# A change to a kernel

A Trainium2 kernel in raw Bass. Each change is traced through the code before it is run; then its result is given, and at the end why.

## The inputs

From the reference program:

~~~python
D_MODEL = 1024
BATCH = 1
SEQ = 512
DEPTH = 2
N_MIXERS = 2
N_HYENA = (DEPTH + 1) // 2
N_RWKV = DEPTH // 2
RMS_EPS = 1e-6
HY_ORDER = 2
HY_N_PROJ = HY_ORDER + 1
HY_SHORT_CONV = 3
HY_EMB = 33
HY_BANDS = (HY_EMB - 1) // 2
HY_FILTER_WIDTH = 64
HY_DECAY_TARGET = 1e-2
HY_FAST_DECAY_PCT = 0.3
HY_SLOW_DECAY_PCT = 1.5
RW_HEAD = 64
RW_HEADS = D_MODEL // RW_HEAD
RW_DECAY_LORA = 64
RW_ICLR_LORA = 64
RW_VRES_LORA = 32
RW_GATE_LORA = 128
RW_GN_EPS = RW_HEAD * 1e-5
RW_N_LERP = 6
D_FF = ((8 * D_MODEL // 3 + 255) // 256) * 256
FFN_CONV = 3
_first_inputs = first_inputs
_narrow_inputs = first_inputs
DEPTH_2 = 1
MLA_HEADS = 4
QK_NOPE_DIM = 64
QK_ROPE_DIM = 32
V_HEAD_DIM = 64
Q_RANK = D_MODEL // 4
KV_RANK = D_MODEL // 8
ROPE_BASE = 10000.0
Q_BLOCK = 128
SG_GROUPS = 4
SG_WIDTH = D_MODEL // 4
SG_CHUNK = 128
CONV_WIDTH = D_MODEL // 4
CONV_K = 3
POOL_WINDOWS = (2, 4, 8, 16)
POOL_WIDTH = D_MODEL // 4
POOL_GROUP = POOL_WIDTH // 4
N_BRANCH = 4
EPS = 1e-6
N_MOD = 6
def setup_inputs(seed=0):
    out = dict(first_inputs(seed))
    for name, value in second_inputs(seed + 1).items():
        if name != "x":
            out[name + "_2"] = value
    for name, value in third_inputs(seed + 2).items():
        if name != "x":
            out[name + "_3"] = value
    return out
def setup_inputs(seed=0):
    import zlib
    import numpy as np
    out = dict(_drawn_inputs(seed))
    spreads = {}
    factors = {'gate_b_2': 3.44,
     'b_dw_3': 5.614,
     'g_conv_ln_3': 3.853,
     'b_conv_ln_3': 3.636,
     'g_out_attn_3': 3.644,
     'g_out_conv_3': 3.742,
     'g_norm2_3': 2.696}
    for name, (base, spread) in spreads.items():
        noise = np.random.default_rng([zlib.crc32(name.encode()), seed]).standard_normal(out[name].shape)
        drawn = base * np.exp(spread * noise) if base else spread * noise
        out[name] = jnp.asarray(drawn.astype(out[name].dtype))
    for name, factor in factors.items():
        out[name] = (out[name] * factor).astype(out[name].dtype)
    return out
~~~

## The kernel

This version passes the check below. Parts that the changes do not touch are left out, as marked.

~~~python
from contextlib import ExitStack, nullcontext
import numpy as np
import concourse.bass as bass
from concourse import mybir
F32 = mybir.dt.float32
F32R = mybir.dt.float32r
I32 = mybir.dt.int32
ACT = mybir.ActivationFunctionType
ALU = mybir.AluOpType
AX = mybir.AxisListType
P = 128
S = 512
D = 1024
DT = D // P
# ... lines 15 to 17 left out
RING = 4
AHEAD = 3
SLAB = 1024
# ... lines 21 to 29 left out
HY_EMB, HY_W = 33, 64
# ... lines 31 to 61 left out
STREAM = [
# ... lines 63 to 66 left out
    ("up1", 2 * F1T, 1, 2 * F1T), ("down1", 8, 3, 24),
    ("in2", 16, 1, 16), ("gate2a", 16, 1, 16), ("br2_2", 8, 0, 2), ("br2_3", 8, 0, 2), ("gate2b", 16, 1, 16),
    ("br2_0", 8, 0, 2), ("br2_1", 8, 0, 2), ("out2", 8, 1, 8),
    ("ff1a_2", F2T // 2, 1, F2T // 2), ("ff2a_2", 8, 2, 16), ("ff1b_2", F2T // 2, 1, F2T // 2), ("ff2b_2", 8, 2, 16),
    ("in3a", 7, 1, 7), ("in3b", 14, 1, 14), ("v3", 4, 0, 4), ("out3", 8, 1, 8),
# ... lines 72 to 78 stand in the diff
        self.name, self.tiles, self.per_tile, self.slabs = name, tiles, per_tile, slabs
        self.slab0, self.tile0, self.shared0 = slab0, tile0, shared0
        self.split0 = self.run_end = None
STAGE = {}
NSLAB = _tile = _shared = 0
for _name, _n, _s, _all in STREAM:
    STAGE[_name] = Stage(_name, _n, _s, _all, NSLAB, _tile, _shared)
# ... lines 86 to 89 left out
for _run in SPLIT:
    for _name in _run:
        STAGE[_name].split0, STAGE[_name].run_end = _split, STAGE[_run[-1]].slab0 + STAGE[_run[-1]].slabs
        _split += STAGE[_name].slabs
# ... lines 94 to 117 left out
class Tile:
    def __init__(self, st, j, it, body):
        self.st, self.j, self.it, self.body = st, j, it, body
        self.idx = j if it is None else it * body + j
        self.bank = (st.tile0 + j) % BANKS
    def ready(self):
        v = self.st.slab0 + (self.j + 1) * self.st.per_tile
# ... lines 125 to 128 left out
def loop_tiles(eng, st, steps=None, body=8):
    full = st.tiles // body if st.per_tile and st.tiles >= 2 * body else 0
    peel = st.tiles - full * body if full else 0
    for j in range(peel):
        yield Tile(st, j, None, body)
    if full:
        if steps:
            steps.restart()
        with eng.Fori(0, full) as it:
            for j in range(peel, peel + body):
                yield Tile(st, j, it, body)
            if steps:
                steps.restart()
    else:
        for j in range(st.tiles):
            yield Tile(st, j, None, body)
def build(nc, d, out):
    ctx = ExitStack()
    with ctx:
# ... lines 148 to 154 left out
        with nc.sbuf_tensor("w_high", [P, RING, SLAB], F32R) as w_high:
            pass
        scratch = sb("scratch", [P, RING, SLAB])
        def in_arena(*tensors):
            with ExitStack() as place:
                return [place.enter_context(nc.sbuf_tensor(n, [P, tiles, S], F32R)) for n, tiles in tensors]
# ... lines 161 to 167 left out
        _, H3_high, _, H3_low = in_arena(("gap4", 21), ("in3_high", DT), ("gap7", 24), ("in3_low", DT))
        _, mask2, _, sel3, _, mask3 = in_arena(("gap9", 30), ("mask2", 1), ("gap10", 4), ("sel3", 3), ("gap11", 10), ("mask3", 1))
        EYE, CAUSAL, CHUNKED = slice(0, P), slice(P, 2 * P), slice(2 * P, 2 * P + 64)
# ... lines 171 to 173 left out
        arena = sb("arena", [P, NT, S])
        with nc.sbuf_tensor("w_low", [P, RING, SLAB], F32R) as w_low:
            pass
        ring = sb("ring", [P, RING, SLAB])
        X = sb("X", [P, DT, S])
        with nc.sbuf_tensor("h_low", [P, DT, S], F32R) as h_low:
            pass
        H = sb("H", [P, DT, S])
# ... lines 182 to 184 left out
        gp = ctx.enter_context(nc.psum_tensor("gp", [P, BANKS, S], F32))
# ... lines 186 to 188 left out
        def const(name, lo=0, hi=None):
            w = dict(CONSTS)[name]
            return cst[:, COFF[name] + lo:COFF[name] + (w if hi is None else hi)]
        ident, ones, bones = const("ident"), const("ones"), const("bones")
        landed = [sem(f"landed{i}") for i in range(RING)]
        slab_done = sem("slab_done")
# ... lines 195 to 206 left out
        def slab_wait(pe, slab, it=None, per_it=0):
            v = 16 * (slab // RING + 1)
            pe.wait_ge(landed[slab % RING], v if it is None else it * (16 * per_it // RING) + v)
        def bank_wait(pe, t):
            if t.it is not None or t.st.tile0 + t.j >= BANKS:
                pe.wait_ge(drained[t.bank], t.bank_uses())
        def stream_pe(pe, name, rhs, ksizes=None, width=P, before=None, body=8):
            st = STAGE[name]
            kt = ksizes or [DT] * st.per_tile
            for t in loop_tiles(pe, st, None, body):
                if before:
                    before(t)
                bank_wait(pe, t)
                k = 0
                for s, n in enumerate(kt):
                    slab = st.slab0 + t.j * st.per_tile + s
                    slab_wait(pe, slab, t.it, t.body * st.per_tile)
                    for i in range(n):
                        last = nc.tensor.matmul(gp[0:width, t.bank, :], ring[:, slab % RING, i * P:i * P + width],
                                                rhs(k, t), start=(k == 0), stop=(k == sum(kt) - 1))
                        k += 1
                    last.then_inc(slab_done, 1)
        high_ready, low_ready = sem("high_ready"), sem("low_ready")
        def split_act(act, slab, st, it=None, per_it=0):
            v = 16 * (slab // RING + 1)
            act.wait_ge(landed[slab % RING], v if it is None else it * (16 * per_it // RING) + v)
            nc.scalar.activation(w_high[:, slab % RING, :], ring[:, slab % RING, :], ACT.Copy).then_inc(high_ready, 1)
        def split_first_act(act, name, lo=0, hi=AHEAD):
            st = STAGE[name]
            for s in range(lo, hi):
                split_act(act, st.slab0 + s, st)
        def split_ahead_act(act, t):
            st, per = t.st, t.st.per_tile
            for s in range(per):
                slab = st.slab0 + t.j * per + s
                if t.it is None and slab + AHEAD >= st.run_end:
                    continue
                split_act(act, slab + AHEAD, st, t.it, t.body * per)
# ... lines 245 to 247 left out
        def split_pool(pool, g, run, lo=0, hi=None):
            st = STAGE[run[0]]
            n = (sum(STAGE[name].slabs for name in run) if hi is None else hi) - lo
            slab0, split0, body = st.slab0 + lo, st.split0 + lo, 8
            def low(slab, count):
                pool.wait_ge(high_ready, count)
                nc.gpsimd.tensor_tensor(w_low[:, slab % RING, :], ring[:, slab % RING, :], w_high[:, slab % RING, :],
                                        ALU.subtract).then_inc(low_ready, 1)
            if n >= body:
                with pool.Fori(0, n // body) as it:
                    for j in range(body):
                        low(slab0 + j, it * body + (split0 + j + 1))
            for j in range(n // body * body, n):
                low(slab0 + j, split0 + j + 1)
        def split_pe(pe, name, high, low, ksizes=None, before=None, body=8, beside=None, between=None, opening=0):
            st = STAGE[name]
            kt = ksizes or [DT] * st.per_tile
            def low_wait(t, s):
                j = t.j * st.per_tile + s
                pe.wait_ge(low_ready, st.split0 + j + 1 if t.it is None else
                           t.it * (t.body * st.per_tile) + (st.split0 + j + 1))
            def passes(t, s, i, k):
                if between:
                    between(t.j, k)
                slab, w = st.slab0 + t.j * st.per_tile + s, slice(i * P, (i + 1) * P)
                for q, (wt, x) in enumerate(((w_high, high), (w_high, low), (w_low, high))):
                    last = nc.tensor.matmul(gp[:, t.bank, :], wt[:, slab % RING, w], x(k), start=(k == 0 and q == 0),
                                            stop=(k == sum(kt) - 1 and q == 2))
                return last
            def opened(tiles):
                for k in range(DT):
                    before(k)
                    for t in tiles:
                        if k == 0:
                            bank_wait(pe, t)
                            low_wait(t, 0)
                        last = passes(t, 0, k, k)
                        if k == DT - 1:
                            last.then_inc(slab_done, 1)
            if opening:
                opened([Tile(st, j, None, body) for j in range(opening)])
            for t in loop_tiles(pe, st, None, body):
# ... lines 290 to 293 left out
                bank_wait(pe, t)
                k = 0
                for s, n in enumerate(kt):
# ... lines 297 to 302 left out
                    last.then_inc(slab_done, 1)
# ... lines 304 to 306 left out
        def high_act(act, a, high, shift=None, keep=False):
            for k in range(DT):
# ... lines 309 to 311 left out
                if keep:
                    a(nc.scalar.activation(H[:, k, :], H[:, k, :], ACT.Identity, bias=bias))
                if bias is None or keep:
                    nc.scalar.activation(high(k), H[:, k, :], ACT.Copy).then_inc(h_high, 1)
                else:
                    nc.scalar.activation(high(k), H[:, k, :], ACT.Identity, bias=bias).then_inc(h_high, 1)
        def split_h_dve(dve, v, high, low, make, shift=None):
            def lower(k):
                dve.wait_ge(h_high, n_dve.high + k + 1)
                if shift is None:
                    nc.vector.tensor_tensor(low(k), H[:, k, :], high(k).bitcast(F32), ALU.subtract).then_inc(h_ready, 1)
                else:
                    nc.vector.scalar_tensor_tensor(out=low(k), in0=H[:, k, :], scalar=pcol("b_ada3", shift * DT + k),
# ... lines 325 to 334 left out
        def split_norm_dve(dve, v, gain, parts, g0=0):
# ... lines 336 to 338 left out
            split_h_dve(dve, v, tiles_of(parts), tiles_of(parts, DT), lambda k: nc.vector.scalar_tensor_tensor(
                out=H[:, k, :], in0=X[:, k, :], scalar=pcol(gain, g0 + k), in1=root[:], op0=ALU.mult, op1=ALU.mult))
# ... lines 341 to 376 left out
        def inverse_root(act, a, scale, eps, bank=0, into=None):
# ... lines 378 to 397 left out
        def consume_wait(eng, t):
            st = t.st
            if st.per_tile:
                eng.wait_ge(slab_done, t.ready())
            elif t.j < st.tiles - 1:
                eng.wait_ge(shared_done, st.shared0 + t.j + 1)
            else:
                eng.wait_ge(slab_done, st.slab0 + st.slabs)
        def shared_tile_done(t, last):
            if t.j < t.st.tiles - 1:
                last.then_inc(shared_done, 1)
# ... lines 409 to 535 left out
        u_ready, ut_psum, ut_ready = sem("u_ready"), sem("ut_psum"), sem("ut_ready")
# ... lines 537 to 550 left out
        def kdft_wait(eng, n):
            if n % 2:
                eng.wait_ge(slab_done, STAGE["hy_kdft"].slab0 + n // 2 + 1)
            else:
                eng.wait_ge(dft_ready, n // 2 + 1)
        def udft_wait(eng, n):
            if n % 4 == 3:
                eng.wait_ge(slab_done, STAGE["hy_udft"].slab0 + n // 4 + 1)
            else:
                eng.wait_ge(dft_ready, 2 + n // 4 * 3 + n % 4 + 1)
        def hyena_pe(pe):
            split_x = h_parts_before(pe)
            def beside(j):
# ... lines 564 to 566 left out
                if 3 <= j <= 5:
# ... lines 568 to 572 left out
                    rows = HY_EMB if i == 0 else HY_W
# ... lines 574 to 601 left out
            for j in range(2):
                slot = (st.slab0 + j) % RING
                slab_wait(pe, st.slab0 + j)
                for c in range(2):
# ... lines 606 to 616 left out
                    last.then_inc(slab_done if c else dft_ready, 1)
            st = STAGE["hy_udft"]
            for j in range(4):
                slot = (st.slab0 + j // 2) % RING
                slab_wait(pe, st.slab0 + j // 2)
                for c in range(2):
# ... lines 623 to 628 left out
                    for q in range(2):
                        for tk in range(2):
                            lo = (j % 2) * 512 + (2 * q + tk) * P
# ... lines 632 to 634 left out
                    last.then_inc(slab_done if n % 4 == 3 else dft_ready, 1)
            st = STAGE["hy_idft"]
            for s in range(2):
                slab_wait(pe, st.slab0 + s)
            pe.wait_ge(spec_read, K_READ + 8)
            for t in loop_tiles(pe, st):
                bank_wait(pe, t)
                for s, base in enumerate((hYR, hYI)):
# ... lines 643 to 649 left out
                    if t.j == st.tiles - 1:
                        last.then_inc(slab_done, 1)
# ... lines 652 to 726 left out
        def hyena_dve(dve, v):
# ... lines 728 to 777 left out
            for n in range(4):
                j, c = n // 2, n % 2
                ps = (aux, gp)[c]
                for q, base in enumerate((hKR, hKI)):
# ... lines 782 to 784 left out
                    lo = arena[:, base + 2 * (j + 2) + c, :]
# ... lines 786 to 839 left out
        ADA_HEAD, ADA_LOOP = 4, 20
# ... lines 841 to 958 left out
        HEADS = (LO, HI)
# ... lines 960 to 1020 left out
        def quarter_mm(out, lhsT, rhs, rows, cols, start=True):
# ... lines 1022 to 1024 left out
        def rwkv_pe(pe):
# ... lines 1026 to 1035 left out
            for t in loop_tiles(pe, st):
                bank_wait(pe, t)
                slab_wait(pe, st.slab0 + t.j)
# ... lines 1039 to 1042 left out
                last.then_inc(slab_done, 1)
# ... lines 1044 to 1058 left out
            def values(p, bank):
                for j in range(NCH // 2):
                    last = nc.tensor.transpose(bank[:, j * P:(j + 1) * P], arena[:, wV + p, j * P:(j + 1) * P], ident)
                last.then_inc(rw_vtok, 1)
# ... lines 1063 to 1068 left out
            for name in ("rw_a2", "rw_w2"):
                st = STAGE[name]
                slab_wait(pe, st.slab0)
                slot = st.slab0 % RING
                for t in loop_tiles(pe, st):
                    bank_wait(pe, t)
# ... lines 1075 to 1079 left out
                    if t.j == st.tiles - 1:
                        last.then_inc(slab_done, 1)
# ... lines 1082 to 1120 left out
            def inverse(it):
                for d in DIRS:
                    pe.wait_ge(rw_mb, n2(it, d))
                with pe.Fori(0, LOOPED) as lv:
                    for d in DIRS:
# ... lines 1126 to 1129 left out
                        for j, p, h in TILES:
                            out = aux[HEADS[h], 2 * (1 - d) + p, cs(j)]
                            rows = HEADS[side_of(d, p)]
# ... lines 1133 to 1274 left out
            slab_wait(pe, st.slab0)
            pe.wait_ge(rw_gn, DT)
            for t in loop_tiles(pe, st):
                if t.j < 4:
                    scales(4 + t.j)
                bank_wait(pe, t)
# ... lines 1281 to 1284 left out
                if t.j == st.tiles - 1:
                    last.then_inc(slab_done, 1)
# ... lines 1287 to 1374 left out
        def rwkv_pool(pool, g):
            split_pool(pool, g, ("rw_r", "rw_k", "rw_v"))
            pool.wait_ge(slab_done, STAGE["rw_a2"].slab0 + 1)
# ... lines 1378 to 1416 left out
        def rwkv_dve(dve, v):
# ... lines 1418 to 1432 left out
            for m in range(1, len(MIX)):
                if m >= 2:
                    st = STAGE[MIX_STAGE[m - 2]]
                    dve.wait_ge(slab_done, st.slab0 + (m - 1 if m - 2 < 3 else st.slabs))
# ... lines 1437 to 1508 left out
            dve.wait_ge(slab_done, STAGE["rw_w2"].slab0 + 1)
# ... lines 1510 to 1741 left out
        def attention_pe(pe, A, beside=None):
            def score(i):
# ... lines 1744 to 1749 left out
                lo, m = u.mask
                nc.tensor.matmul(gp[:, n % A.banks, lo:u.nk], A.eye, m, start=False, stop=True,
                                 skip_group_check=True).then_inc(at_score, 1)
            def values(i):
                u, n = A.units[i], A.u0 + i
                pe.wait_ge(at_pt, n + 1)
                for b in range(u.nk // P):
                    last = nc.tensor.matmul(u.out, u.v(b), A.pt(n)[:, b * P:(b + 1) * P],
                                            start=(b == 0), stop=(b == u.nk // P - 1))
                last.then_inc(at_pv, 1)
# ... lines 1760 to 1884 left out
        def two_pool(pool, g):
            split_pool(pool, g, ("in2", "gate2a"), 0, AHEAD)
            pool.wait_ge(slab_done, STAGE["in2"].slab0)
# ... lines 1888 to 1891 left out
            split_pool(pool, g, ("gate2b",))
            ffn2_pool(pool, g, 2)
        def two_pe(pe):
# ... lines 1895 to 1914 left out
            def branch(b):
                pe.wait_ge((mla_out, sg_out, conv_out, pool_out)[b], 2)
                st = STAGE[f"br2_{b}"]
                for t in loop_tiles(pe, st):
                    bank_wait(pe, t)
                    for k in range(2):
                        slab = st.slab0 + k
                        if t.j == 0:
                            slab_wait(pe, slab)
                        last = nc.tensor.matmul(gp[:, t.bank, :], ring[:, slab % RING, t.j * P:(t.j + 1) * P],
                                                arena[:, bOUT + 2 * b + k, :], start=(k == 0), stop=(k == 1))
                        if t.j == st.tiles - 1:
                            last.then_inc(slab_done, 1)
                    shared_tile_done(t, last)
# ... lines 1929 to 1937 left out
            for g in range(4):
                rows = slice((g % 2) * 64, (g % 2) * 64 + 64)
                nc.tensor.matmul(aux[rows, g // 2, :].rearrange("p (n t) -> p n t", n=4), ones[0:1, 0:64],
                                 SGB[:, g * P:(g + 1) * P].unsqueeze(1).broadcast_to((1, 4, P)), start=True, stop=False,
                                 skip_group_check=True)
                for n in range(4):
                    last = nc.tensor.matmul(aux[rows, g // 2, n * P:(n + 1) * P],
# ... lines 1945 to 1981 left out
            stream_pe(pe, "out2", lambda k, t: H[:, k, :])
# ... lines 1983 to 2009 left out
        def two_act(act, a):
# ... lines 2011 to 2074 left out
            post_norm_act(act, a, "out2", o_ready, "ff1a_2")
# ... lines 2076 to 2078 left out
            copy_act(act, a, "ff2a_2", arena_tiles(0), done=o_ready)
            ffn2_relu_act(act, a, 2, 1)
            squares_beside_act(act, a, "ff2b_2", arena_tiles(0), arena_tiles(8), lambda k: act.wait_ge(o_sum, k + 1))
            norm_act(act, a, 0, None, None, None, 1.0 / D)
        def trig_dve(v, step):
# ... lines 2084 to 2088 left out
            elif step == 1:
                reduce_angle(v, nc.vector, s, t)
                v(nc.vector.tensor_copy(c, ang))
            elif step == 2:
# ... lines 2093 to 2099 left out
        def two_dve(dve, v):
# ... lines 2101 to 2159 left out
            def gated(b):
                for t in loop_tiles(dve, STAGE[f"br2_{b}"]):
                    g, m = arena[:, bG + (b % 2) * DT + t.j, :], H[:, t.j, :]
# ... lines 2163 to 2196 left out
            for t in loop_tiles(dve, STAGE["ff2b_2"], v):
# ... lines 2198 to 2206 left out
        dCA, dCG, dIQ, dIK, dQ, dK, dV, dAT, dCV = 0, 4, 8, 12, 13, 17, 21, 25, 29
# ... lines 2208 to 2213 left out
        IW_ROWS = arena[:, 44, :]
        TOP8 = arena[:, 45, 64:72]
        CNT = arena[:, 45, 72:73]
        padded = lambda lo: arena[:, lo:lo + 2, :].rearrange("p a b -> p (a b)")[:, 0:CONVK - 1 + S]
        PAD, POOL_PAD = padded(51), padded(62)
        QUADS, SHIFTS, GROUP = 8, 4, 32
        REACH = S + SHIFTS * (QUADS - 1)
        QPAD = [arena[:, lo:lo + 2, :].rearrange("p a b -> p (a b)")[:, 0:REACH + SHIFTS - 1] for lo in (59, 51)]
        SHIFTED = [arena[:, lo:lo + 5, :].rearrange("p a b -> p (a b)")[:, 0:4 * REACH].rearrange("p (g u) -> p g u", g=4)
                   for lo in (53, 0)]
        QUAD_AT = ((5, 6), (7, 58))
        EYE32 = arena[:, 50, P:P + GROUP]
        quad = lambda i, m, g: arena[:, QUAD_AT[i][m // 4], (m % 4 * 4 + g) * GROUP:(m % 4 * 4 + g + 1) * GROUP]
        QUAD_PAIRS = {-1: (0, 1), 0: (2, 3, 4), 1: (5, 6, 7), 3: (8, 9, 10), 4: (11, 12, 13), 5: (14, 15)}
        tap = lambda i, k: pcol("w_dw3", i * CONVK + k)
        TAPPED = arena[:, 61, :]
        hsq = lambda i: arena[:, 31 + i % 2, :]
        HST = arena[:, 50, 0:4 * 2 * AH]
        HQ = HST.rearrange("p (b g h) -> p b g h", g=2, h=AH)[:, :, 0, :]
        hst = lambda b, h: HST[:, b * 2 * AH + h:b * 2 * AH + h + 1]
        IN3 = [dCA + 1, dCG + 1, dIK, dIQ, dIQ + 1, dIQ + 2, dIQ + 3, dCA, dCG, *range(dQ, dV),
               dCA + 3, dCA + 2, dCG + 3, dCG + 2]
        in3_at = lambda tile: IN3.index(tile) + 1
        TAP = lambda m: arena[:, dAT + m % 4, :]
        OWN_TAPS = 9
        MOD = lambda j, k: pcol("b_ada3", j * DT + k)
        rot_in = sem("rot_in")
        in3_ready, iw_ready, iw_psum = sem("in3_ready"), sem("iw_ready"), f_dec
        hd_back, hd_root, hd_normed = f_pre, f_arg, f_sin
        ro_psum, ro_ready = f_k, f_kread
        cv_tap, cv_used, cv_pad, cv_own, hd_sq = u_ready, ut_psum, ut_ready, y_terms, yspec
        ix_psum, ix_relu, ix_used, sel_ready = sem("ix_psum"), sem("ix_relu"), sem("ix_used"), sem("sel_ready")
        dsa_out, an_ready, cl_ready, cn_ready = (sem(x) for x in "dsa_out an_ready cl_ready cn_ready".split())
        half = lambda h: slice((h % 2) * 64, (h % 2) * 64 + 64)
# ... lines 2248 to 2250 left out
        q_cols = lambda qb: slice(qb * P, (qb + 1) * P)
        score_banks = lambda i: slice(2 * (i % 2), 2 * (i % 2) + 2)
# ... lines 2253 to 2266 left out
        IW_AT = ((3, 0), (4, 0))
        IN3A_TURN = {(4, 6): 0, (5, 3): 1, (6, 0): 2, (6, 5): 3}
        IN3B_TURN = {(0, 3): 4, (11, 0): 5, (11, 1): 6, (11, 2): 7, (13, 0): 8, (13, 3): 9, (13, 6): 10}
        IN3B_INDEX = {(1, 3): (0, 1, 2), (1, 5): (3,), (1, 6): (4,), (1, 7): (5,), (2, 0): (6,), (2, 1): (7,),
# ... lines 2271 to 2279 stand in the diff
        cv_quad, cv_prod = f_comb, hy_ready
# ... lines 2281 to 2287 stand in the diff
            pool.dma_start(ROTS, d["rots"]).then_inc(rot_in, 16)
            split_pool(pool, g, run, AHEAD, 11)
            g(nc.gpsimd.memset(POOL_PAD[:, 0:CONVK - 1], 0.0))
            def product(i, pad):
# ... lines 2292 to 2294 left out
            for s in range(11, 21):
                split_pool(pool, g, run, s, s + 1)
                if s == 11:
                    product(0, POOL_PAD)
                    g(nc.gpsimd.tensor_scalar(y, POOL_PAD[:, CONVK - 1:], tap(0, CONVK - 1), pcol("b_dw3", 0),
                                              ALU.mult, ALU.add))
                else:
                    k = s - 12
# ... lines 2303 to 2320 stand in the diff
                    g.go(nc.gpsimd.tensor_tensor(arena[:, at_, :].rearrange("p (n c) -> p n c", c=GROUP),
                                                 EYE32.unsqueeze(1).broadcast_to((P, 16, GROUP)),
                                                 w.unsqueeze(2).broadcast_to((P, 16, GROUP)), ALU.mult))
                g.tell(cv_quad)
            for m in range(len(TAPS)):
# ... lines 2326 to 2328 left out
                nc.gpsimd.tensor_tensor(y, y, TAP(m), ALU.add).then_inc(cv_used, 1)
# ... lines 2330 to 2347 left out
        def three_pe(pe):
            norm_pe(pe, DT, Hk)
            constants_pe(3)
            def index_weights():
                for k in range(DT):
                    g, w = k % 4, POFF["iw3"] + k * AH
                    last = nc.tensor.matmul(aux[g * GROUP:(g + 1) * GROUP, 1, :], par[:, w:w + GROUP], H[:, k, :],
# ... lines 2355 to 2365 left out
            def turn(n):
                if n == 0:
                    pe.wait_ge(iw_ready, 2)
                pe.wait_ge(in3_ready, in3_at(ROTATED[n]))
                if n == 5:
                    pe.wait_ge(ix_relu, 2 * AH)
                if n >= 3:
                    pe.wait_ge(ro_ready, n - 2)
                nc.tensor.matmul(ro_bank(n), const("perm_dsa"), arena[:, ROTATED[n], :], start=True,
                                 stop=True).then_inc(ro_psum, 1)
            def index(heads):
                for n in heads:
                    qb, h = n // AH + 1, n % AH
                    if n == 0:
                        pe.wait_ge(ro_ready, 5)
                    if n == 2 * AH:
                        pe.wait_ge(ro_ready, len(ROTATED))
                    if n >= 3:
                        pe.wait_ge(ix_relu, n - 2)
                    nc.tensor.matmul(ix_bank(n)[:, 0:(qb + 1) * P], arena[half(h), dIQ + h // 2, qb * P:(qb + 1) * P],
                                     arena[half(h), dIK, 0:(qb + 1) * P], start=True, stop=True).then_inc(ix_psum, 1)
# ... lines 2387 to 2396 left out
            def root_back(i):
                if i == 0:
                    pe.wait_ge(hd_root, 2)
                else:
                    pe.wait_ge(hd_normed, i)
                for b in range(4):
                    for h in (2 * i, 2 * i + 1):
                        last = nc.tensor.matmul(aux[half(h), 0, b * P:(b + 1) * P], hst(b, AH + h).broadcast_to((P, HD)),
                                                ident, start=True, stop=True)
                last.then_inc(hd_back, 1)
            def beside_in3a(j, k):
# ... lines 2408 to 2411 left out
                if (j, k) in IN3A_TURN:
                    turn(IN3A_TURN[j, k])
            def beside_in3b(j, k):
                if (j, k) in IN3B_TURN:
                    turn(IN3B_TURN[j, k])
                if (j, k) in IN3B_INDEX:
                    index(IN3B_INDEX[j, k])
                if (j, k) in IN3B_STAT:
                    head_sums_of(IN3B_STAT[j, k])
# ... lines 2421 to 2444 stand in the diff
                pe.wait_ge(cv_folded, USED + n + 1)
                nc.tensor.matmul(aux[:, 3, :], ones, src, start=True, stop=True).then_inc(cv_sum, 1)
            def quad_products(steps):
                for step in steps:
# ... lines 2449 to 2454 left out
                    for g in range(4):
                        last = nc.tensor.matmul(aux[g * GROUP:(g + 1) * GROUP, 3, :], quad(i, m, g),
                                                SHIFTED[i][:, g, SHIFTS * m:SHIFTS * m + S], start=(m == 0),
# ... lines 2458 to 2476 left out
        def pairs_pe(pe, beside):
            def score(i):
                qb, hp, nk = qb_of(i), hp_of(i), nk_of(i)
                lo, chosen = (64, mask3[:, 0, CHUNKED]) if qb == 0 else (0, sel3[:, qb - 1, 0:nk])
# ... lines 2481 to 2487 left out
                for h in range(2):
                    last = nc.tensor.matmul(gp[:, 2 * (i % 2) + h, lo:nk], mask3[:, 0, EYE], chosen, start=False, stop=True,
                                            skip_group_check=True)
                last.then_inc(at_score, 1)
            def turn(i, h):
                qb, nk = qb_of(i), nk_of(i)
                at0 = h * nk if qb < 2 else 0
                pe.wait_ge(at_norm, PAIR0 + 2 * i + h + 1)
                if i:
                    pe.wait_ge(at_pt, PAIR0 + 2 * i + (0 if qb < 2 else h))
                for b in range(qb + 1):
                    last = nc.tensor.transpose(aux[:, 2, at0 + b * P:at0 + (b + 1) * P],
                                               arena[:, chances(i) + h, b * P:(b + 1) * P], ident)
                last.then_inc(at_tr, 1)
            def values(i):
                qb, hp = qb_of(i), hp_of(i)
                pe.wait_ge(at_pt, PAIR0 + 2 * i + 2)
                if qb >= 2 and hp == 0:
                    pe.wait_ge(dsa_root, USED + qb - 1)
                for b in range(qb + 1):
                    for h in range(2):
                        last = nc.tensor.matmul(head_out(i, h), arena[:, dV + b, (2 * hp + h) * HD:(2 * hp + h + 1) * HD],
                                                arena[:, turned(i) + h, b * P:(b + 1) * P], start=(b == 0), stop=(b == qb),
                                                skip_group_check=True)
                last.then_inc(at_pv, 1)
# ... lines 2513 to 2515 left out
            for i in range(PAIRS):
                if i + 2 < PAIRS:
                    score(i + 2)
                turn(i, 0)
                if qb_of(i) < 2:
                    turn(i, 1)
                if i:
                    values(i - 1)
                if qb_of(i) >= 2:
                    turn(i, 1)
                beside(i)
            values(PAIRS - 1)
# ... lines 2528 to 2533 left out
        def out3_pe(pe, channel_sum):
            st = STAGE["out3"]
            tiles = list(loop_tiles(pe, st))
            def products(t, ks):
                for i in ks:
                    last = nc.tensor.matmul(gp[:, t.bank, :], ring[:, (st.slab0 + t.j) % RING, i * P:(i + 1) * P],
                                            arena[:, dAT + i, :], start=(i == 0), stop=(i == DT - 1))
                return last
            def attention_half(t):
                bank_wait(pe, t)
                slab_wait(pe, st.slab0 + t.j)
# ... lines 2545 to 2547 left out
            for t in tiles[0:RING - 1]:
                attention_half(t)
            channel_sum(2, CV_SQ(3))
            attention_half(tiles[RING - 1])
            pe.wait_ge(cn_ready, 4)
            for t in tiles[0:RING]:
                products(t, range(4, DT)).then_inc(slab_done, 1)
            for t in tiles[RING:]:
                bank_wait(pe, t)
                slab_wait(pe, st.slab0 + t.j)
                products(t, range(DT)).then_inc(slab_done, 1)
        def three_act(act, a):
            assert n_act.x == 7 * DT
            pre_norm_act(act, a)
            high_act(act, a, tiles_of(H3_high), 0, True)
            def relus(heads):
                for n in heads:
                    w = (n // AH + 2) * P
                    act.wait_ge(ix_psum, n + 1)
                    if n >= 2:
                        act.wait_ge(ix_used, n - 1)
                    nc.scalar.activation(REL(n)[:, 0:w], ix_bank(n)[:, 0:w], ACT.Relu).then_inc(ix_relu, 1)
# ... lines 2570 to 2582 left out
            for t in loop_tiles(act, STAGE["in3a"]):
# ... lines 2584 to 2593 left out
            for t in loop_tiles(act, STAGE["in3b"]):
                relus(relus_of(IN3B_INDEX, t.j))
# ... lines 2596 to 2602 left out
            def taps(lo, hi):
                for m in range(lo, hi):
                    if m == 0:
                        act.wait_ge(cv_pad, 1)
                    if m >= 4:
# ... lines 2608 to 2620 stand in the diff
                act.wait_ge(at_pv, PAIR0 + 4 * qb + 4)
                nc.scalar.activation(arena[:, dAT:dAT + 4, q_cols(qb)], aux[:, qb % 2, :].rearrange("p (h t) -> p h t", h=4),
                                     ACT.Copy).then_inc(dsa_out, 1)
            def root_of(dst, src):
                a(nc.scalar.activation(dst, src, ACT.Ln, scale=1.0 / 512, bias=const("eps")))
# ... lines 2626 to 2634 left out
            def beside(i):
                if i == 0:
                    taps(20, len(TAPS))
# ... lines 2638 to 2715 left out
        def modulated_norm_dve(dve, v, gain, high, low, shift=None):
# ... lines 2717 to 2719 left out
            split_h_dve(dve, v, high, low, lambda k: nc.vector.scalar_tensor_tensor(
                out=H[:, k, :], in0=X[:, k, :], scalar=pcol(gain, k), in1=root[:], op0=ALU.mult, op1=ALU.mult), shift)
# ... lines 2722 to 2731 left out
        def three_dve(dve, v):
# ... lines 2733 to 2737 left out
            modulated_norm_dve(dve, v, "g_norm13", tiles_of(H3_high), tiles_of(H3_low))
# ... lines 2739 to 2745 left out
            def convolve(steps):
                i, acc = 1, aux[:, 0, :]
                for step in steps:
# ... lines 2749 to 2751 left out
                    elif step == 1:
# ... lines 2753 to 2773 left out
            def rounds(qb, lo, hi):
                sc, wk = SCORE[:, 0:(qb + 1) * P], WORK[:, 0:(qb + 1) * P]
                for k in range(lo, hi):
# ... lines 2777 to 2779 left out
            def select(qb, steps=range(9)):
                sc, wk, sel = SCORE[:, 0:(qb + 1) * P], WORK[:, 0:(qb + 1) * P], SELM(qb)
                thr = TOP8[:, 7:8]
                for step in steps:
                    if step == 0:
                        v(nc.vector.tensor_scalar(sel, sc, thr, None, ALU.is_gt))
                    elif step == 1:
                        v(nc.vector.tensor_reduce(CNT, sel, AX.X, ALU.add))
                    elif step == 2:
                        v(nc.vector.tensor_scalar(CNT, CNT, -1.0, float(TOPK), ALU.mult, ALU.add))
                    elif step == 3:
                        v(nc.vector.tensor_scalar(sc, sc, thr, None, ALU.is_equal))
                    elif step == 4:
                        v(nc.vector.tensor_tensor_scan(wk, sc, sc, 0.0, ALU.add, ALU.max))
                    elif step == 5:
                        v(nc.vector.tensor_scalar(wk, wk, CNT, None, ALU.is_le))
                    elif step == 6:
                        v(nc.vector.tensor_tensor(wk, wk, sc, ALU.mult))
                    elif step == 7:
# ... lines 2799 to 2831 left out
            def head_squares(qb):
                dve.wait_ge(dsa_out, qb + 1)
                o = arena[:, dAT:dAT + 4, q_cols(qb)]
                nc.vector.tensor_tensor(AT_SQ(qb).rearrange("p (h t) -> p h t", h=4), o, o, ALU.mult).then_inc(dsa_sq, 1)
            def head_norms(qb):
                dve.wait_ge(dsa_root, USED + qb + 1)
                for k in range(4):
                    o = arena[:, dAT + k, q_cols(qb)]
                    nc.vector.scalar_tensor_tensor(out=o, in0=o, scalar=pcol("g_out_attn3", k), in1=ROOT_AT[:, q_cols(qb)],
                                                   op0=ALU.mult, op1=ALU.mult).then_inc(an_ready, 1)
            def beside(i):
                if i < 5:
                    rounds(3, 5 + 2 * i, 7 + 2 * i)
                elif i < 8:
# ... lines 2846 to 2874 left out
        def load_slabs(sp, lo, hi, beside=None, every=1):
            w = d["weights"]
            def straight(g):
                sp.wait_ge(slab_done, g - RING + 1)
                sp.dma_start(ring[:, g % RING, :], w[g]).then_inc(landed[g % RING], 16)
                if beside and (g - lo) % every == 0:
                    beside(sp, (g - lo) // every)
            first = lo
            full = (hi - first) // RING
            groups = w[first:first + full * RING].rearrange("(n s) p c -> n s p c", s=RING)
            with sp.Fori(0, full) as it:
                for j in range(RING):
                    slot = (first + j) % RING
                    sp.wait_ge(slab_done, it * RING + (first + j - RING + 1))
                    sp.dma_start(ring[:, slot, :], groups[it, j]).then_inc(landed[slot], 16)
# ... lines 2890 to 2893 left out
        def load_ada(sp):
            w = d["weights"]
            for i in range(ADA_HEAD):
                sp.wait_ge(slab_done, ADA0 + i - RING + 1)
                sp.dma_start(ring[:, (ADA0 + i) % RING, :], w[ADA0 + i]).then_inc(landed[(ADA0 + i) % RING], 16)
# ... lines 2899 to 2901 left out
            lo = ADA0 + ADA_HEAD
            load_slabs(sp, lo, lo + sparse, lambda sp, i, it, per: ada_load(sp, ADA_HEAD + i, it, per), 2)
            lo += sparse
            load_slabs(sp, lo, lo + dense - RING, lambda sp, i, it, per: ada_load(sp, half + i, it, per))
            lo += dense - RING
            for i in range(half + dense - RING, MODS):
                sp.wait_ge(slab_done, lo - RING + 1)
                sp.dma_start(ring[:, lo % RING, :], w[lo]).then_inc(landed[lo % RING], 16)
                ada_load(sp, i)
                lo += 1
            load_slabs(sp, lo, STAGE["out3"].slab0)
# ... lines 2913 to 2923 left out
        def _(sp):
            w = d["weights"]
            sp.dma_start(par[:], d["par"]).then_inc(par_in, 16)
            for k in range(DT // 2):
                sp.dma_start(X[:, 2 * k:2 * k + 2, :], d["x"][:, 2 * k:2 * k + 2, :]).then_inc(x_in[k], 16)
                if k == 0:
                    sp.dma_start(ring[:, 0, :], w[0]).then_inc(landed[0], 16)
            sp.dma_start(cst[:], d["cst"]).then_inc(cst_in, 16)
            for s in range(1, RING):
                sp.dma_start(ring[:, s, :], w[s]).then_inc(landed[s], 16)
# ... lines 2934 to 2943 left out
            for i in range(2):
                for g in range(4):
                    for s in range(SHIFTS):
                        sp.dma_start(SHIFTED[i][s * GROUP:(s + 1) * GROUP, g, :],
                                     QPAD[i][g * GROUP:(g + 1) * GROUP, s:s + REACH]).then_inc(cv_in[i], 16)
# ... lines 2949 to 2991 left out
def dft_tables():
# ... lines 2993 to 2999 left out
    turn = w[None, :half.size]
# ... lines 3001 to 3147 left out
        np.triu(np.ones((P, P), np.float32))], axis=1))
# ... lines 3149 to 3185 left out
~~~

## The check

Each version is built for the chip and then run in the instruction-level simulator with its race detector on. The run must end, and the outputs must be finite and agree with the reference within bounds. A version can fail by a data race, a semaphore race, a deadlock, NaN or inf, wrong values, a read of memory that it has not written, or a refusal by the build. The simulator fills memory that was never written with NaN and refuses most reads of bytes that still belong to an earlier tile.

## Change 1, to the kernel above

~~~diff
--- before.py
+++ after.py
@@ -72,7 +72,7 @@
     ("ff1a_3", F2T // 2, 1, F2T // 2), ("ff2a_3", 8, 2, 16), ("ff1b_3", F2T // 2, 1, F2T // 2), ("ff2b_3", 8, 2, 16),
 ]
 SPLIT = [("hy_in",), ("hy_out", "up0", "down0"), ("rw_r", "rw_k", "rw_v"), ("rw_o", "up1", "down1", "in2", "gate2a"), ("gate2b",),
-         ("ff1a_2", "ff2a_2", "ff1b_2", "ff2b_2", "in3a", "in3b"),
+         ("ff1a_2", "ff2a_2", "ff1b_2", "ff2b_2", "in3a", "in3b", "v3"),
          ("ff1a_3", "ff2a_3", "ff1b_3", "ff2b_3")]
 class Stage:
     def __init__(self, name, tiles, per_tile, slabs, slab0, tile0, shared0):
@@ -2271,9 +2271,9 @@
                       (6, 0): (8, 9), (7, 0): (10,), (7, 1): (11,), (7, 2): (12,), (7, 3): (13,), (7, 4): (14,),
                       (7, 6): (15,)}
         IN3B_STAT = {(3 + i, 5): i for i in range(8)}
-        V3_TURN = {(0, 1): 11, (0, 6): 12}
-        V3_BACK = {(0, 3): 0, (1, 0): 1, (1, 3): 2, (1, 6): 3}
-        V3_INDEX = {(2, 0): (16, 17, 18), (2, 2): (19,), (2, 3): (20,), (2, 4): (21,), (2, 5): (22,), (2, 6): (23,)}
+        V3_TURN = {1: 11, 7: 12}
+        V3_BACK = {4: 0, 9: 1, 13: 2, 17: 3}
+        V3_INDEX = {19: (16, 17, 18), 21: (19,), 23: (20,), 25: (21,), 27: (22,), 29: (23,)}
         def relus_of(table, j):
             return [n for (tile, _), heads in table.items() if tile == j for n in heads]
         TAPS = range(OWN_TAPS, CONVK - 1)
@@ -2281,7 +2281,7 @@
         cv_in, cv_freed = x_in[0:2], lora_ready
         CV_IN0, CV_FREED0 = 16, 3
         def three_pool(pool, g):
-            run = ("in3a", "in3b")
+            run = ("in3a", "in3b", "v3")
             split_pool(pool, g, run, 0, AHEAD)
             pool.wait_ge(x_ready, 7 * DT)
             pool.dma_start(ROTC, d["rotc"]).then_inc(rot_in, 16)
@@ -2303,18 +2303,21 @@
                     g(nc.gpsimd.tensor_scalar(TAPPED, POOL_PAD[:, k:k + S], tap(0, k), None, ALU.mult))
                     g(nc.gpsimd.tensor_tensor(y, y, TAPPED, ALU.add))
             g.tell(cv_pad)
+            split_pool(pool, g, run, 21, 23)
             g.go(nc.gpsimd.tensor_tensor(EYE32, const("eye64", 0, GROUP), const("eye64", GROUP, 2 * GROUP), ALU.add))
             pool.wait_ge(cv_own, 1)
             g.go(nc.gpsimd.memset(QPAD[1][:, CONVK - 1 + S:], 0.0))
             pool.wait_ge(in3_ready, in3_at(dCG + 3))
             g.go(nc.gpsimd.tensor_tensor(QPAD[1][:, CONVK - 1:CONVK - 1 + S], arena[:, dCA + 3, :], arena[:, dCG + 3, :],
                                          ALU.mult))
+            split_pool(pool, g, run, 23, 24)
             pool.wait_ge(in3_ready, in3_at(dCG + 2))
             g.go(nc.gpsimd.memset(QPAD[0][:, 0:CONVK - 1], 0.0))
             g.go(nc.gpsimd.memset(QPAD[0][:, CONVK - 1 + S:], 0.0))
             g.go(nc.gpsimd.tensor_tensor(QPAD[0][:, CONVK - 1:CONVK - 1 + S], arena[:, dCA + 2, :], arena[:, dCG + 2, :],
                                          ALU.mult))
             g.tell(cv_pad)
+            split_pool(pool, g, run, 24, 25)
             for i in range(2):
                 for q, at_ in enumerate(QUAD_AT[i]):
                     w = par[:, bass.ds(POFF["w_quad3"] + 32 * i + 16 * q, 16)]
@@ -2421,24 +2424,28 @@
             split_pe(pe, "in3a", tiles_of(H3_high), tiles_of(H3_low), before=h_parts_before(pe), between=beside_in3a, opening=AHEAD)
             split_pe(pe, "in3b", tiles_of(H3_high), tiles_of(H3_low), between=beside_in3b)
             st = STAGE["v3"]
-            for t in loop_tiles(pe, st):
-                bank_wait(pe, t)
-                for k in range(DT):
-                    slab = st.slab0 + k // 2
-                    if t.j == 0 and k % 2 == 0:
-                        slab_wait(pe, slab)
-                    if (t.j, k) in V3_TURN:
-                        turn(V3_TURN[t.j, k])
-                    if (t.j, k) in V3_BACK:
-                        root_back(V3_BACK[t.j, k])
-                    if (t.j, k) in V3_INDEX:
-                        index(V3_INDEX[t.j, k])
-                    last = nc.tensor.matmul(gp[:, t.bank, :], H[:, k, t.j * P:(t.j + 1) * P],
-                                            ring[:, slab % RING, (k % 2) * S:(k % 2 + 1) * S],
-                                            start=(k == 0), stop=(k == DT - 1))
-                    if t.j == st.tiles - 1 and k % 2:
-                        last.then_inc(slab_done, 1)
-                shared_tile_done(t, last)
+            tiles = list(loop_tiles(pe, st))
+            for n in range(DT * st.tiles):
+                k, t = n // st.tiles, tiles[n % st.tiles]
+                slab, w = st.slab0 + k // 2, slice((k % 2) * S, (k % 2 + 1) * S)
+                if k == 0:
+                    bank_wait(pe, t)
+                if t.j == 0 and k % 2 == 0:
+                    pe.wait_ge(low_ready, st.split0 + k // 2 + 1)
+                if n in V3_TURN:
+                    turn(V3_TURN[n])
+                if n in V3_BACK:
+                    root_back(V3_BACK[n])
+                if n in V3_INDEX:
+                    index(V3_INDEX[n])
+                rows = slice(t.j * P, (t.j + 1) * P)
+                for q, (x, wt) in enumerate(((H3_high, w_high), (H3_low, w_high), (H3_high, w_low))):
+                    last = nc.tensor.matmul(gp[:, t.bank, :], x[:, k, rows], wt[:, slab % RING, w],
+                                            start=(k == 0 and q == 0), stop=(k == DT - 1 and q == 2))
+                if k % 2 and t.j == st.tiles - 1:
+                    last.then_inc(slab_done, 1)
+                elif k == DT - 1:
+                    shared_tile_done(t, last)
             for b in range(BANKS):
                 pe.wait_ge(drained[b], (STAGE["out3"].tile0 - b + BANKS - 1) // BANKS)
             def channel_sum(n, src):
@@ -2608,13 +2615,15 @@
                         act.wait_ge(cv_used, m - 3)
                     k = TAPS[m]
                     nc.scalar.activation(TAP(m), POOL_PAD[:, k:k + S], ACT.Copy, scale=tap(0, k)).then_inc(cv_tap, 1)
-            taps(0, 4)
+            split_act(act, STAGE["v3"].slab0 + STAGE["v3"].slabs - 1, STAGE["v3"])
+            taps(0, 12)
+            relus([n for heads in V3_INDEX.values() for n in heads])
+            taps(12, 16)
             for t in loop_tiles(act, STAGE["v3"]):
-                relus(relus_of(V3_INDEX, t.j))
                 consume_wait(act, t)
                 a.go(nc.scalar.activation(arena[:, dV + t.j, :], gp[:, t.bank, :], ACT.Copy))
                 a.tell(drained[t.bank])
-                taps(4 + 4 * t.j, 8 + 4 * t.j)
+            taps(16, 20)
             def kept(qb):
                 if qb == 0:
                     act.wait_ge(cv_used, len(TAPS))
~~~

### Trace

1. The hunks in order.
 - SPLIT: "v3" (4 tiles, per_tile 0, 4 slabs) joins the run that ends in "in3b". This changes `split0`, `run_end` and the counts of `high_ready` and `low_ready`.
 - V3_TURN, V3_BACK, V3_INDEX: re-keyed from (tile, k) to a flat index n.
 - three_pool: `run` gains "v3". New `split_pool` calls cover 21..22, 23 and 24; they touch ring/`w_low`, `w_high`, `low_ready`.
 - three_pe: v3 becomes k-major over four banks, with three passes. It reads `H3_high`, `H3_low`, `w_high`, `w_low` where it read `H` and `ring`. The `slab_wait` gives way to `low_ready`.
 - three_act: one extra `split_act`, then `taps(0, 12)`, all v3 relus and `taps(12, 16)` ahead of the v3 drain loop, with `taps(16, 20)` after it.

2. Split counts. in3a has 7 slabs and in3b 14, so v3 is run slabs 21..24. Neither stage reaches `2 * body` = 16 tiles, so `t.it` is None. `split_ahead_act` skips only if `slab + AHEAD >= st.run_end`, and `run_end` is now 25 in run numbering. In3b tile 11 (slab 18) splits 21, tile 12 splits 22, tile 13 splits 23. The added `split_act` splits 24. Pool ranges 0..3, 3..11, 11..21, 21..23, 23..24, 24..25 cover each slab once and in order. The next run's `split0` moves by 4 with the cumulative `_split`. The counts agree.

3. Slot reuse. Slab 24 lands after `slab_done` reaches `g - RING + 1`, that is, after slab 20. The `w_high` slot is written after that landing, so PE has finished its previous contents. `w_low` is allocated, released, and then `ring` is allocated, so the low half replaces ring bytes in place after `high_ready`. PE waits for `low_ready` per slab before reading. The dropped `slab_wait` is implied by landed, then `high_ready`, then `low_ready`.

4. PE semaphores. With t = n % 4 and k = n // 4, `k % 2 and t.j == st.tiles - 1` holds at n = 7, 15, 23, 31, giving four `slab_done`. At n = 28, 29, 30 `shared_tile_done` adds three `shared_done`. `consume_wait` asks for `shared0 + 1`, +2, +3 and then `slab0 + 4`. All are met. The four tiles use separate banks, each opened by its own k == 0, q == 0 matmul, so the interleaved groups do not clear each other's bits.

5. Does moving relus forward deadlock? At n = 19 PE issues heads 16..18, at n = 21 head 19, at n = 29 head 23. Head 19 needs `ix_relu` 17, so ACT must have passed `taps(0, 12)`. Tap 11 waits `cv_used` 8, which Pool raises after its quads, behind slab 24's split. That split needs only the `split_act` placed ahead of the taps. PE's n = 0..20 does not hold Pool in any printed line. The old order also ran taps 0..11 ahead of these relus, with the drains of tiles 0 and 1 between. No cycle appears; Pool's lines 2326 to 2328 and DVE's order are partly left out.

6. New PE reads: where do `H3_high` and `H3_low` lie? `in_arena(("gap4", 21), ("in3_high", DT), ("gap7", 24), ("in3_low", DT))` puts high in arena tiles 21..28 and low in 53..60, given that the arena reuses the base of these released placements. The rest of the layout fits this: `PAD` is 51..52, `TAPPED` 61 and `POOL_PAD` 62, all around 53..60. Earlier v3 read `H`, so those sixteen tiles were free once in3b ended. Now they must live until n = 31.

7. Who writes tiles 21..28 during v3? `dV` = 21 and `dAT` = 25. The drains write `arena[:, dV + t.j, :]` = 21..24 after tile t's last matmul at n = 28 + t. By then all k = 0..3 reads are done and only k = 7, tile 28, is in use. Those writes are safe.

8. The taps: `TAP = lambda m: arena[:, dAT + m % 4, :]` is tiles 25..28, exactly `H3_high` k = 4..7. ACT runs `taps(0, 12)` right after `split_act`. Tap 0 waits only `act.wait_ge(cv_pad, 1)`, told by Pool ahead of `split_pool(pool, g, run, 21, 23)`. Taps 1..3 add no wait, and taps 4.. wait on Pool's `cv_used`. No wait there concerns PE's v3 progress; slab 24's landing shows only that slab 20 is done.

9. Does PE order itself against tap 0? PE reads tile 25 at n = 16..19 (k = 4). Its gate is `low_ready` of slab 23, issued from Pool before slab 24's split, and no tap feeds that. The index call at n = 19 asks for `ix_relu` 14, an earlier relu. So ACT's write of tile 25 and PE's stationary read of tile 25 at n = 16 have no ordering either way. The same holds for tile 26 at n = 20. From n = 21 on, `ix_relu` 17 orders PE after taps 0..11, so tiles 26..28 hold tap products instead of normalized input. The race is joined by certain wrong data.

10. Low half. Pool writes `QPAD[0]` (tiles 59, 60) after `in3_at(dCG + 2)` = 21, the last in3b tile, and before slab 24's split. PE's k = 6, 7 wait for that split and therefore read tiles 59 and 60 after the clobber. After the second `cv_pad` tell, the DMAs into `SHIFTED[0]`, starting at tile 53, can land on `H3_low` k = 0..4. Their wait lines are left out. Pool's quads reach tile 58 (`QUAD_AT[1]`), which is k = 5.

11. Weighing. The splits, counts and banks close. The operands moved to `H3_high` and `H3_low` outlive the interval the arena plan gives them. The first fault expected is the unordered pair of ACT tap 0 writing arena tile 25 and PE reading `H3_high[:, 4]`, which the race detector should report. On a chip, the overwritten k = 5..7 inputs would give wrong `dV` values. A data race is forecast.

Verdict before the run: it fails with a data race (chance of passing: 4 in 100).

### Result

The version failed with a data race.

~~~text
RaceCondition: Single-core race (core 0)
WRITE(arena) without proper synchronization with prior op READ(in3_low) which is PE instruction #15798, but this WRITE is only synchronized with PE instructions through #15796. The current op is SDMA packets on HWDGE queue of SP (qSPDynamicHW) engines 0,1,2,3,4,5,6,7,8,9,10,11,12,13,14,15 (#420 on engine 0).
Prior Instruction I-13785 :  PE Matmult out=[dt.float32@gp_set:[[2048, 128], [1, 512]]] in=[dt.float32r@w_high_set+1024:[[4096, 128], [1, 512]], dt.float32r@in3_low_set:[[4096, 128], [1, 128]]] start_tensor_calc=False stop_tensor_calc=False tile_size=(128, 128) tile_position=(0, 0) 
Current Instruction I-386 :  SP DMACopy wait:S[ut_ready]>=2 out=[dt.float32@arena_set+27136:[[33792, 32], [1, 540]]] in=[dt.float32@arena_set+30208:[[33792, 32], [1, 540]]] queue=qSPDynamicHW mode=Copy oob_is_err=True cce_op=AluOpType.bypass single_packet=False ant_dge_precooked=False  update:S[x_in0]+=16
~~~

## Trying a fix

Step 10 found it: after `cv_pad` (here `ut_ready`) reaches 2, SP copies from tile 59 (30208 / 512) into tile 53 (27136 / 512), which is `in3_low` k = 0. PE still reads that. `QPAD[0]`, the quads in tile 58 and step 9's taps must follow v3's reads of their bytes too.

~~~diff
--- before.py
+++ after.py
@@ -2311,5 +2311,6 @@
             g.go(nc.gpsimd.tensor_tensor(QPAD[1][:, CONVK - 1:CONVK - 1 + S], arena[:, dCA + 3, :], arena[:, dCG + 3, :],
                                          ALU.mult))
-            split_pool(pool, g, run, 23, 24)
+            split_pool(pool, g, run, 23, 25)
+            pool.wait_ge(slab_done, STAGE["v3"].slab0 + STAGE["v3"].slabs)
             pool.wait_ge(in3_ready, in3_at(dCG + 2))
             g.go(nc.gpsimd.memset(QPAD[0][:, 0:CONVK - 1], 0.0))
@@ -2318,5 +2319,4 @@
                                          ALU.mult))
             g.tell(cv_pad)
-            split_pool(pool, g, run, 24, 25)
             for i in range(2):
                 for q, at_ in enumerate(QUAD_AT[i]):
@@ -2617,12 +2617,10 @@
                     nc.scalar.activation(TAP(m), POOL_PAD[:, k:k + S], ACT.Copy, scale=tap(0, k)).then_inc(cv_tap, 1)
             split_act(act, STAGE["v3"].slab0 + STAGE["v3"].slabs - 1, STAGE["v3"])
-            taps(0, 12)
             relus([n for heads in V3_INDEX.values() for n in heads])
-            taps(12, 16)
             for t in loop_tiles(act, STAGE["v3"]):
                 consume_wait(act, t)
                 a.go(nc.scalar.activation(arena[:, dV + t.j, :], gp[:, t.bank, :], ACT.Copy))
                 a.tell(drained[t.bank])
-            taps(16, 20)
+            taps(0, 20)
             def kept(qb):
                 if qb == 0:
~~~

Pool finishes the split of slab 24, then waits for the last `slab_done` of v3, so `QPAD[0]`, the second `cv_pad`, the SP copies and the quads follow every PE read. ACT's taps follow the last v3 drain. PE needs neither during v3, so no cycle shows, and the split counts still cover 0..24 once. Left-out users of `scratch`, whose bytes `w_high` shares, or left-out DVE writes to tiles 53..60 could still race. A pass is somewhat more likely than not. Chance of passing: 62 in 100.

The patched version passed the check.

The patched version passed, so with the later Pool and ACT work the check found no deadlock and no race in the left-out lines; it was not run on a chip. The patch removes the fault and keeps the three passes, but orders more than the fault needs. It gives up the overlap of v3 with the taps, quads and copies. The try makes all the quads and the taps follow the end of v3, which is too strong. Quads in tiles 5 and 7 needed no wait for v3, and the quads in tile 58 and the taps into tiles 25 and 26 could follow `slab_done` at `slab0 + 3`. No run tested the ACT hunk alone.

## Why change 1 failed

Bytes that one engine still has to read may be overwritten by another engine or by a DMA only when waits or explicit drains, direct or in a chain, order the write after the read; the code and the message show this order missing here. Before the change v3 read `H`, so the arena copies were dead once in3b ended.

A chip would be harmed too: its engines synchronize only through semaphores, by the Trainium skill's "Trainium Architecture — The Big Picture". `QPAD[0]` certainly overwrites tile 59 and 31 columns of tile 60 before k = 6 and 7.

The trace in hindsight. The forecast was right. Steps 6 and 10 decided it. Step 11 picked the wrong first pair: "the first fault expected is the unordered pair of ACT tap 0" and PE's read of `H3_high[:, 4]`; the run reported the SP copy of step 10. Step 9's "The index call at n = 19 asks for `ix_relu` 14" is short: heads 16, 17, 18 ask for 14, 15, 16; all are earlier relus, so its conclusion stands. Step 10 left the DMA's waits open; the message shows one, on `ut_ready`. The tap overlap of steps 8 and 9 was not the pair reported, and the patched version starts the taps after the v3 drains, so no run tested it alone.

To carry over. When a loop switches to a longer-lived copy of its input inside a shared arena, list every tile that copy occupies and check that each later writer of those tiles, DMA copies included, is ordered after the loop's last read of the bytes that it writes, by its own wait, by an explicit drain or through a chain of others.
